# A change to a kernel

A Trainium2 kernel in raw Bass. Each change is traced through the code before it is run; then its result is given, and at the end why.

## The inputs

From the reference program:

~~~python
D_MODEL = 1024
BATCH = 1
SEQ = 2048
DEPTH = 1
DEC_BATCH = 8
DEC_SEQ = 4
PAST_LEN = 2048
PAGE_SIZE = 128
W_GROUP = D_MODEL // 4
D_MIX = 4 * W_GROUP
N_HEADS = 4
HEAD_DIM = W_GROUP // N_HEADS
N_IN_COLS = 9 * W_GROUP
CONV_A = 4
CONV_B = 3
RGLRU_C = 8.0
POOL_WINDOWS = (2, 4, 8, 16)
POOL_BUF = max(POOL_WINDOWS) - 1
POOL_GROUP = W_GROUP // len(POOL_WINDOWS)
D_FF = 4 * D_MODEL
Q_BLOCK = 128
SB_BIAS_INIT = -7.0
ALPHA = (2.0 * DEPTH) ** 0.25
BETA = (8.0 * DEPTH) ** -0.25
LN_EPS = 1e-5
kernel_name = "hybrid_parallel_heads_decode_step"
~~~

The reference program's inputs, by name, type and shape:

~~~text
x_prompt: float32 [1, 2048, 1024]
x_sample: float32 [8, 4, 1024]
cache_k: float32 [1, 160, 128, 4, 64]
cache_v: float32 [1, 160, 128, 4, 64]
state_rglru_h: float32 [1, 8, 256]
state_conv_a: float32 [1, 8, 3, 256]
state_conv_b: float32 [1, 8, 2, 256]
state_pool: float32 [1, 8, 15, 256]
page_table: int32 [8, 16]
ln_in_g: float32 [1024]
ln_in_b: float32 [1024]
w_in: float32 [1, 1024, 2304]
conv_a_w: float32 [1, 4, 256]
conv_a_b: float32 [1, 256]
lru_wa: float32 [1, 4, 64, 64]
lru_ba: float32 [1, 256]
lru_wx: float32 [1, 4, 64, 64]
lru_bx: float32 [1, 256]
lru_lambda: float32 [1, 256]
conv_b_w: float32 [1, 3, 256]
sb_bias: float32 [1, 4]
pool_w: float32 [1, 4, 64, 64]
pool_scale: float32 [1, 256]
w_out: float32 [1, 1024, 1024]
ln1_g: float32 [1, 1024]
ln1_b: float32 [1, 1024]
w_ff1: float32 [1, 1024, 4096]
w_ff2: float32 [1, 4096, 1024]
ln2_g: float32 [1, 1024]
ln2_b: float32 [1, 1024]
~~~

## The kernel

This version passes the check below. Parts that the changes do not touch are left out, as marked.

~~~python
from contextlib import ExitStack, contextmanager
import numpy as np
import concourse.bass as bass
from concourse import mybir
F32 = mybir.dt.float32
F32R = mybir.dt.float32r
I32 = mybir.dt.int32
ACT = mybir.ActivationFunctionType
ALU = mybir.AluOpType
P = 128
D = 1024
KT = D // P
# ... lines 13 to 16 left out
BLK = 416
NB = TOK // BLK
ROW = 104
NR = BLK // ROW
NC_IN = 18
FT = 32
HF = FT // 2
NN = 8
D1 = 4
PRO = KT + NN
SA_, SB_ = 0, HF - NN
SC_ = SB_ + HF
SD_ = SC_ + HF
SE_ = SD_ + D1
SD2 = SE_ + KT
SN_ = SD2 + HF - D1
STEPS = SN_ + NN
LAST = STEPS - KT - NN
TOTAL = PRO + (NB - 1) * STEPS + LAST
HD = 64
NH = 4
PAGE = 128
NPG = 16
PAST = NPG * PAGE
RING = 4
QT = SEQ // P
AHEAD = 2
# ... lines 44 to 49 stand in the diff
WINDOWS = (2, 4, 8, 16)
XA, GA, XB, GB, GC, Q, K, V, XP = range(9)
ORDER = [(g, c) for g in (XA, GA, XB, GC, GB, XP, K, V, Q) for c in (0, 1)]
AT = {gc: n for n, gc in enumerate(ORDER)}
K0 = AT[K, 0]
PCW, PCB, PBA, PBX, PLAM, PBW, PSC, PINV, NPV = 0, 4, 5, 6, 7, 8, 11, 12, 13
SO_H, SO_A, SO_B, SO_P = 0, 1 + DECB, 1 + DECB + BUFA * (1 + DECB), 1 + DECB + (BUFA + BUFB) * (1 + DECB)
SO_N = (1 + DECB) * (1 + BUFA + BUFB + BUFP)
NATB = NR * NB
XFB = NB * KT // 2
CONST_ALL = 16 * 18
def ext_of(tile, halo):
    a = SEQ + halo
    return tile[:, a:a + DECB * (halo + DECT)].rearrange("p (b t) -> p b t", b=DECB)
def new_of(tile):
    return tile[:, SEQ:TOK].rearrange("p (b t) -> p b t", b=DECB)
def ext_at(tile, halo):
    a = LASTW + halo
    return tile[:, a:a + DECB * (halo + DECT)].rearrange("p (b t) -> p b t", b=DECB)
def tile_of(t, k):
    return t[:, bass.ds(k, 1), :].rearrange("p o t -> p (o t)")
def rev(ap):
    return ap[:, ::-1]
def base_of(b):
# ... lines 74 to 104 left out
CH = SEQ // CHW
# ... lines 106 to 144 left out
def p_slot(p):
    return p if p < GRP else SLOT_OF.get(p, p % 2)
def last_p_step(p):
    return P_AT[p, NB - 1] if (p, NB - 1) in P_AT else P_AT[p, NB - 2]
def freed_by(p):
    return FREED.get(p, p - 2)
def p_taus(j, half):
    tau = 2 * (j - 78) + 1 + half
    return [tau] if 0 <= tau < ALONE else []
V_AT_STEP = {78: 0, 81: 1, 83: 2}
V_AT_SLOT = {24: 3, 40: 4, 60: 5, 80: 6, 110: 7}
def v_made(h, a):
    return 2 * a + h // 2
def v_tiles_done(tau):
    return len(V_AT_STEP) + len([t for t in V_AT_SLOT if t < tau])
TOPS = [t for t in range(N_UNITS) if SETS[t // 4][0] == SETS[t // 4][2]]
def last_bank(half, m):
    if half == 0:
        return (N_P + N_STEPS - 3 + m) % 3
    return last_bank(0, m - 1) if m else 3
def unit(t):
    v, i = divmod(t, 4)
    c, h, a = SETS[v]
    return v, i, CHW if a < c else (i + 1) * P, a == c
def build(nc, x_all, w_all, pvec, lnp, rows2, gates_a, gates_x, poolw, sbh, sbr, masks, ident_d, ck, cv, ptab,
          st_h, st_a, st_b, st_p, y_out, kv_out, so_out):
    ctx = ExitStack()
# ... lines 172 to 177 stand in the diff
        x1_d = nc.dram_tensor("x1_scratch", (KT, P, TOK), F32, kind="Internal").ap()
        vt_d = nc.dram_tensor("v_scratch", (CH, 2, P, 2, 4 * P), F32, kind="Internal").ap()
        y_d = nc.dram_tensor("mixed_scratch", (KT, P, TOK), F32, kind="Internal").ap()
# ... lines 181 to 188 stand in the diff
        hs = sb("hs", [P, 2, DECB])
        bias_h = sb("bias_h", [P, NH + 1])
        nbias_h = sb("nbias_h", [P, NH + 1])
        bn = sb("bn", [P, 4, 2, 6])
        mv = sb("mv", [P, 4, 2])
        var = sb("var", [P, 4])
        std = sb("std", [P, 4])
        rstd = sb("rstd", [P, 4])
        nmr = sb("nmr", [P, 4])
        gsel = sb("gsel", [P, 2, 3, P])
        lam = sb("lam", [P, 2, 8])
# ... lines 200 to 213 stand in the diff
                ax = sb("a_x", [P, 2, LASTW + BUFA + DECB * (BUFA + DECT)], F32, f)
                ag = sb("a_gate", [P, 2, BLK], F32, f)
                axc = sb("a_conv", [P, 2, BLK], F32, f)
                ar = sb("a_r", [P, BLK], F32, f)
                ai = sb("a_i", [P, BLK], F32, f)
                aq = sb("a_root", [P, BLK], F32, f)
                at = sb("a_t", [P, BLK], F32, f)
                ah_ = sb("a_state", [P, 2, BLK], F32, f)
                bx = sb("b_x", [P, BUFB + BLK], F32, f)
                bc = sb("b_c", [P, BUFB + BLK], F32, f)
                bg = sb("b_gate", [P, BLK], F32, f)
                bu = sb("b_u", [P, LASTW + BUFB + DECB * (BUFB + DECT)], F32, f)
                bo = sb("b_out", [P, BLK], F32, f)
                dx = sb("d_x", [P, 2, LASTW + BUFP + DECB * (BUFP + DECT)], F32, f)
                d1 = sb("d_sum_a", [P, LASTW + BUFP + DECB * (BUFP + DECT)], F32, f)
                d2 = sb("d_sum_b", [P, LASTW + BUFP + DECB * (BUFP + DECT)], F32, f)
# ... lines 230 to 236 stand in the diff
        def x_hi(b):
            return xearly[:, b, 0, :, :] if b < 2 else xlate[:, b - 2, 0, :, :]
        def x_lo(b):
            return xearly[:, b, 1, :, :] if b < 2 else xlate[:, b - 2, 1, :, :]
        def x_full(b, k, n=1):
            t = xf2 if b < NB - 1 and k >= 4 else xf
            return t[:, k % 4:k % 4 + n, :] if n > 1 else t[:, k % 4, :]
        def x_rows(b):
            return rows_b if b % 2 else rows_a
# ... lines 246 to 258 stand in the diff
            hh = sb("h_hi", [P, KT, BLK], F32R, e)
            hl = sb("h_lo", [P, KT, BLK], F32R, e)
            hf = sb("h_full", [P, 2, BLK], F32, e)
            ptb = sb("ptb", [1, DECB * NPG], I32, e)
            sb("behind_ptb", [P, 2 * BLK - P], F32, e)
            with ExitStack() as e4:
                khl = sb("k_hi_lo", [P, 2, 2, CHW], F32R, e4)
                vmk = sb("v_made", [P, 2, 4, P], F32R, e4)
                vhl = sb("v_hi_lo", [P, 4, P], F32R, e4)
# ... lines 268 to 274 stand in the diff
                sS = sb("s_sample", [P, PAST + SMP], F32, e4)
                kqs = sb("qkv_sample", [P, 6, SMP], F32, e4)
                knw = sb("k_new_hi_lo", [P, 2, 2, SMP], F32R, e4)
                vnw = sb("v_new_hi_lo", [SMP, 2, 2 * P], F32R, e4)
                wnw = sb("w_new_hi_lo", [SMP, DECB, 32], F32R, e4)
                sel = sb("row_pairs", [P, 2, 4, 8], F32, e4)
# ... lines 281 to 295 stand in the diff
            ytm = sb("y_low_part", [HD, CHW], F32, e)
            ych = sb("y_head", [HD, CHW], F32, e)
            with ExitStack() as e3:
                nat3 = sb("nat3", [P, NR, D], F32, e3)
            with ExitStack() as e3:
                pg = sb("pages", [P, RING, 4 * 2 * P], F32, e3)
# ... lines 302 to 310 stand in the diff
        s_xin, s_t1st = [sem("xin_in_a"), sem("xin_in_b")], [sem(f"x1_stored{n}") for n in range(4)]
        s_ve, s_std, s_nmr = sem("var_made"), sem("std_made"), sem("nmr_made")
        s_nat, s_natv = sem("tile_normalised"), sem("tile_normalised_by_vector")
        s_root = sem("root_tried")
        s_xr0 = [sem(f"first_rows_in{n}") for n in range(NR)]
        s_bt = sem("back_transposed")
        s_xh, s_xl = sem("x_hi_made"), sem("x_lo_made")
        s_pst, s_ev1 = sem("proj_step_done"), sem("proj_evacuated")
        s_stg = [sem(f"stage_stored{n}") for n in range(STG)]
        s_act, s_dve = sem("act_own"), sem("dve_own")
        s_ain = [sem("a_inputs_in0"), sem("a_inputs_in1")]
        s_bin = sem("b_inputs_in")
        s_din = [sem("d_inputs_in0"), sem("d_inputs_in1")]
        s_hin = sem("lru_states_in")
        s_mzero = sem("gate_weights_zeroed")
        s_axc, s_agp, s_agev, s_aact, s_amade = sem("a_conv_made"), sem("a_gates_done"), sem("a_gates_evacuated"), sem("a_act_done"), sem("ya_made")
        s_bmade = sem("yb_made")
        s_dmean, s_dgp, s_dev = sem("d_mean_made"), sem("d_product_done"), sem("yd_made")
        s_mst = [sem("ya_stored"), sem("yb_stored"), sem("yd_stored")]
        s_lam = sem("lambda_step")
        s_sodone = sem("states_collected")
        s_bm = sem("bmask_made")
        s_pt = sem("page_table_in")
        s_kqs = sem("sample_qkv_in")
# ... lines 335 to 344 left out
        s_kin2, s_khi, s_klo = sem("k_in"), sem("k_hi_made"), sem("k_lo_made")
# ... lines 346 to 378 left out
        def page_loads(eng, u):
# ... lines 380 to 382 left out
            ids = [eng.value_load(ptb[0:1, b * NPG + c * 4 + g:b * NPG + c * 4 + g + 1], min_val=0, max_val=cv.shape[0] - 1)
# ... lines 384 to 386 left out
            for g, page in enumerate(ids):
                eng.dma_start(pg[:, u % RING, g * 2 * P:(g + 1) * 2 * P], src[bass.ds(page, 1)].rearrange("o p n -> p (o n)")).then_inc(
# ... lines 389 to 408 left out
        block = ctx.enter_context(nc.Block())
        @block.sync
        def _(sp):
# ... lines 412 to 415 left out
            def load_raw(p):
                if p >= 2:
                    sp.wait_ge(s_wl, p - 1)
                sp.dma_start(raw[:, p % 2, :], w_all[AT[PORD[p]] if p < NC_IN else p]).then_inc(s_raw[p % 2], 16)
# ... lines 420 to 475 left out
            def load_weights(n):
                sp.wait_ge(s_wl, n + (NC_IN - 1))
                sp.dma_start(raw[:, n % 2, :], w_all[tile_at(n)]).then_inc(s_raw[n % 2], 16)
            def stored(g, half, c):
                if c < 2:
                    for d in range(c * CHW // BLK, (c * CHW + CHW - 1) // BLK + 1):
                        j = P_AT[P_OF[g, half], d]
                        sp.wait_ge(s_stg[j % STG], 16 * (j // STG + 1))
            def load_q(w):
                c, h = divmod(w, NH)
                stored(Q, h // 2, c)
                rows = proj_d[AT[Q, h // 2], HD * (h % 2):HD * (h % 2) + HD, c * CHW:(c + 1) * CHW]
# ... lines 488 to 491 left out
            def load_k(v):
                c, h, a = SETS[v]
                stored(K, h // 2, a)
                rows = kv_out[h // 2, HD * (h % 2):HD * (h % 2) + HD, a * CHW:(a + 1) * CHW]
# ... lines 496 to 499 left out
            def load_v_rows(m):
# ... lines 501 to 507 left out
                sp.dma_start(rows, kv_out[2 + pair, :, a * CHW:(a + 1) * CHW]).then_inc(s_vin2, 16)
# ... lines 509 to 518 left out
            def attention(tau):
# ... lines 520 to 529 left out
                if tau % 4 == 3 and (tau - 7) // 4 in FINAL:
# ... lines 531 to 533 left out
                    sp.dma_start(y_d[4 + h // 2, HD * (h % 2):HD * (h % 2) + HD, c * CHW:(c + 1) * CHW], ych[:, :]).then_inc(s_yc_st, 16)
# ... lines 535 to 642 left out
        def _(pe):
            def turn_back(b, k):
                if k == 0:
                    pe.wait_ge(s_nat, NR * (b + 1))
                    pe.wait_ge(s_natv, 2 * (b + 1))
                if k >= 4 or b:
                    pe.wait_ge(s_xfd if k % 2 else s_xfa, b * 4 + (k - 4) // 2 + 1)
                for j in range(NR):
                    ins = pe.transpose(PS[:, 4 + k % 4, j * ROW:(j + 1) * ROW], x_rows(b)[0:ROW, j, k * P:(k + 1) * P],
                                       ident[0:ROW, 0:ROW])
                ins.then_inc(s_bt, 1)
            def project(j, amid=(), turned=()):
                p, b = P_STEPS[j]
                pe.wait_ge(s_wl, p + 1)
                if j >= 3:
                    pe.wait_ge(s_ev1, j - 2)
                out = PS[:, j % 3, 0:BLK]
                for k in range(KT):
                    if p == 0:
                        pe.wait_ge(s_xl, b * KT + k + 1)
                    if k == KT // 2:
                        if j in V_AT_STEP:
                            turn_v(V_AT_STEP[j])
                        for tau in amid:
# ... lines 667 to 673 stand in the diff
                ins.then_inc(s_pst, 1)
            pe.wait_ge(s_const, 32)
            for k in range(KT):
                turn_back(0, k)
            for b in range(NB):
                for p in range(GRP):
                    if 0 < b < NB - 1 and p >= 2:
                        for k in range(4 * p - 8, 4 * p - 4):
                            turn_back(b + 1, k)
                    if b == 0 and p == 3:
                        for k in range(4):
                            turn_back(1, k)
                    project(b * GRP + p, turned=range(4, KT) if b == 0 and p == 3 else ())
            def a_gates(n):
                pe.wait_ge(s_axc, n + 1)
                for what in (0, 1):
                    if n:
                        pe.wait_ge(s_agev, 2 * n - 1 + what)
                    pe.matmul(PS[:, 6 + what, 0:BLK], gsel[:, n // NB, what, :], axc[:, n % 2, :], start=True, stop=True).then_inc(s_agp, 1)
            def d_product(n):
                pe.wait_ge(s_dmean, n + 1)
                if n:
                    pe.wait_ge(s_dev, n)
# ... lines 697 to 724 left out
            def weigh(v):
# ... lines 726 to 730 left out
                for j in range(4):
                    first = j * P if a == c else 0
                    pe.matmul(PS[:, 3, first:CHW], vhl[:, j, :], wth[:, j, first:CHW], start=(a == c and j == 0), stop=False)
                    ins = pe.matmul(PS[:, 3, first:CHW], vhl[:, j, :], wtl[:, j, first:CHW], start=False, stop=(a == 0 and j == 3))
# ... lines 735 to 748 left out
            def q_window(b, hp):
                return qw[:, (2 * b + hp) * P:(2 * b + hp + 1) * P]
# ... lines 751 to 776 left out
            def sample_scores(u):
# ... lines 778 to 781 left out
                for hp in range(2):
                    for part in range(2):
                        ins = pe.matmul(PS[:, 3, :], q_window(b, hp), ghl[:, u % 2, part, hp * CHW:(hp + 1) * CHW],
# ... lines 785 to 849 left out
            def dense(n, groups=range(KT)):
                kind, b, q, i = step_at(n)
                if 0 in groups:
                    pe.wait_ge(s_wl, n + (NC_IN + 1))
                    if n >= 3:
                        free_bank(n - 3)
                    else:
                        pe.wait_ge(s_ev1, N_P - 2 + n)
                order = KORD if kind == "out" or (kind == "up" and q == 3 and i == KT - 1) else range(KT)
                mh_, ml_ = (hh, hl) if kind == "down" else (ah, al)
                if kind == "late":
                    mh_, ml_ = x_hi(NB - 1), x_lo(NB - 1)
                out = PS[:, (N_P + n) % 3, 0:BLK]
                for g in groups:
                    k = order[g]
                    if b == 3 and n >= base_of(3) and g == 4:
                        sample(n - base_of(3), 1)
                    if n == KT and g == 2:
                        pe.wait_ge(s_oev, KT)
                        second_half(xr, 0)
                    if n == KT + 1 and g == 4:
                        norm1_back(0, range(4))
                    if i == 0:
                        if kind == "down":
                            pe.wait_ge(s_hl, b * FT + q * KT + k + 1)
                        elif kind == "up" and q == 0:
# ... lines 876 to 882 stand in the diff
                    if kind == "up" and q == 3 and i == KT - 1 and b < NB - 1 and g in (1, 3, 5):
                        ins.then_inc(s_afree, 1)
                if KT - 1 in groups:
                    ins.then_inc(s_step, 1)
            def last_tiles(half):
                for m in range(3):
                    n = N_STEPS - 3 + m
                    if half == 0:
                        pe.wait_ge(s_wl, n + (NC_IN + 1))
                        free_bank(n - 3)
                    cols = slice(2 * ROW * half, 2 * ROW * half + 2 * ROW)
                    if half and m:
                        pe.wait_ge(s_hev, m)
                    out = PS[:, last_bank(half, m), cols]
                    for k in range(KT):
# ... lines 898 to 904 stand in the diff
                    ins.then_inc(s_hstep, 1)
            def forward(src, e, j, lnb):
                for k in range(KT):
                    bank = 4 + 2 * (j % 2) + k // 4
                    ins = pe.transpose(PS[0:ROW, bank, (k % 4) * P:(k % 4 + 1) * P], src[:, k, j * ROW:(j + 1) * ROW], ident[:, :])
                ins.then_inc(s_ft, 1)
            def first_half(src):
                for j in range(NR):
                    for k in range(4):
                        ins = pe.transpose(PS[0:ROW, 4 + j, k * P:(k + 1) * P], src[:, k, j * ROW:(j + 1) * ROW], ident[:, :])
                    ins.then_inc(s_fh, 1)
            def second_half(src, done, js=range(NR)):
                for j in js:
                    pe.wait_ge(s_fc, done + j + 1)
                    for k in range(4):
                        ins = pe.transpose(PS[0:ROW, 4 + j, k * P:(k + 1) * P], src[:, 4 + k, j * ROW:(j + 1) * ROW], ident[:, :])
                    ins.then_inc(s_ft, 1)
            def norm1_row(b, j):
                if j == 0:
                    pe.wait_ge(s_oev, (b + 1) * KT)
                    if b == NB - 1:
                        pe.wait_ge(s_yse, 4)
                if j >= 2:
# ... lines 928 to 982 left out
                        norm2_row(b - 1, ROWS2.index(r))
                    if b >= 1 and r == 8:
                        pe.wait_ge(s_row, b * NR)
                    if b == 3:
                        sample(r, 0)
                if n in SLOT_AT:
                    attention(SLOT_AT[n])
                if n == 0:
                    for groups in (range(6), range(6, KT)):
                        for m in range(3):
                            dense(m, groups)
                elif 2 < n < N_STEPS - 3:
                    dense(n)
            last_tiles(0)
            last_tiles(1)
            pe.wait_ge(s_hev, 6)
            second_half(acc, NR, (2, 3))
        @block.scalar
        def _(act):
            own = Tally(act, s_act)
            def split_hi(p):
                act.wait_ge(s_raw[p % 2], 16 * (p // 2 + 1))
                if p >= 4:
# ... lines 1006 to 1012 stand in the diff
                act.wait_ge(s_ve, b + 1)
                act.activation(std[0:ROW, :], var[0:ROW, :], ACT.Sqrt).then_inc(s_std, 1)
            def block_norm(b):
                act.wait_ge(s_nmr, b + 1)
                for j in (0, 2):
                    row = x_rows(b)[0:ROW, j, :]
                    act.activation(row, row, ACT.Identity, bias=nmr[0:ROW, j:j + 1], scale=rstd[0:ROW, j:j + 1]).then_inc(s_nat, 2)
            def block_back(b, ks):
                for k in ks:
                    if k % 2 == 0:
                        act.wait_ge(s_bt, b * KT + k + 1)
                        place_free(act, s_xl, b, k)
                        act.activation(x_full(b, k), PS[:, 4 + k % 4, 0:BLK], ACT.Identity, bias=ln_gb[:, 1, k:k + 1],
                                       scale=ln_gb[:, 0, k:k + 1]).then_inc(s_xfa, 1)
                        wait_apart(act, s_xfa, b * 4 + k // 2 + 1)
                    else:
                        act.wait_ge(s_xfd, b * 4 + k // 2 + 1)
                    act.activation(x_hi(b)[:, k, :], x_full(b, k), ACT.Copy).then_inc(s_xh, 1)
            def put_out(j):
                act.wait_ge(s_pst, j + 1)
                if j >= STG:
                    act.wait_ge(s_stg[j % STG], 16 * (j // STG))
                act.activation(stage[:, j % STG, :], PS[:, j % 3, 0:BLK], ACT.Copy).then_inc(s_ev1, 1)
# ... lines 1036 to 1077 left out
            def d_act(n):
# ... lines 1079 to 1081 left out
                act.activation(d6[:, :], PS[:, 5, 0:BLK], ACT.Copy, bias=0.0, scale=pv[:, n // NB, PSC:PSC + 1]).then_inc(s_dev, 1)
            def round_q(w):
# ... lines 1084 to 1086 left out
                act.activation(qs[:, w % 2, :], qst[:, :], ACT.Copy).then_inc(s_qhi, 1)
            def round_k(v):
# ... lines 1089 to 1091 left out
                act.activation(khl[:, v % 2, 0, :], kst[:, :], ACT.Copy).then_inc(s_khi, 1)
            def round_v(m):
                act.wait_ge(s_vtr, m + 1)
                act.activation(vmk[:, :, :, 0:HD], PS[:, 4, :].rearrange("p (j h d) -> p h j d", h=2, d=HD), ACT.Copy).then_inc(s_vhi, 1)
# ... lines 1096 to 1108 left out
            def round_w(t):
# ... lines 1110 to 1113 left out
                nj = w // P
                act.activation(wth[:, 0:nj, i * P:(i + 1) * P], PS[:, 5 + 2 * (t % 2), 0:w].rearrange("p (j q) -> p j q", q=P),
                               ACT.Copy).then_inc(s_wth, 1)
            def low_part(w):
                act.wait_ge(s_av, FINAL[w] + 1)
                if w:
                    act.wait_ge(s_yc, w)
                act.activation(ytm[:, :], PS[HD:P, 3, :], ACT.Copy).then_inc(s_ylow, 1)
            def attention(tau):
                if 2 <= tau < N_UNITS + 2:
                    round_w(tau - 2)
                if tau < N_UNITS:
                    sigmoids(tau)
                if tau % 4 == 1 and (tau + 3) // 4 in FIRST:
                    round_q(FIRST.index((tau + 3) // 4))
                if tau % 4 == 2 and (tau + 2) // 4 < N_SETS:
                    round_k((tau + 2) // 4)
                if tau in V_AT_SLOT:
                    round_v(V_AT_SLOT[tau])
                if tau % 4 == 2 and (tau - 6) // 4 in FINAL:
                    low_part(FINAL.index((tau - 6) // 4))
            def hi_ahead(n):
                if n >= N_STEPS:
                    return
# ... lines 1138 to 1144 stand in the diff
                act.wait_ge(s_step, n + 1)
                if f >= 2:
                    act.wait_ge(s_hl, f - 1)
                if f == 0:
                    act.wait_ge(s_late, 32)
                act.activation(hf[:, f % 2, :], PS[:, (N_P + n) % 3, 0:BLK], ACT.Relu).then_inc(s_r, 1)
                wait_apart(act, s_r, f + 1)
                act.activation(hf[:, f % 2, :], hf[:, f % 2, :], ACT.Square).then_inc(s_hf, 1)
                wait_apart(act, s_hf, f + 1)
                act.activation(hh[:, i, :], hf[:, f % 2, :], ACT.Copy).then_inc(s_hh, 1)
            def late_out(i):
                act.wait_ge(s_step, KT + i + 1)
                act.activation(stage[:, i, :], PS[:, (N_P + KT + i) % 3, 0:BLK], ACT.Copy).then_inc(s_lev, 1)
            def split_y(b, g):
                k = KORD[2 * g]
                act.wait_ge(s_yin2 if k == 4 else s_yin, 16 * (b + 1) if k == 4 else 32 * (b + 1))
                if b:
                    if g < 3:
                        act.wait_ge(s_afree, (b - 1) * 3 + g + 1)
                    else:
                        act.wait_ge(s_step, base_of(b - 1) + 56)
                act.activation(ah[:, k:k + 2, :], yin[:, k:k + 2, :], ACT.Copy).then_inc(s_yh, 1)
            def row_std(e):
# ... lines 1168 to 1177 left out
            def half_copies(done):
                for j in range(NR):
                    act.wait_ge(s_fh, done + j + 1)
                    act.activation(nat3[0:ROW, j, 0:512], PS[0:ROW, 4 + j, :], ACT.Copy).then_inc(s_fc, 1)
# ... lines 1182 to 1193 left out
            def norm1_back(b, ks):
                for k in ks:
# ... lines 1196 to 1202 left out
                    act.activation(ah[:, k, :], xr[:, k, :], ACT.Copy).then_inc(s_xh, 1)
            def norm2_std(b, j):
                row_std(NR * min(2 * b + 2, 2 * NB - 1) + j)
            def z_low(e):
# ... lines 1207 to 1213 left out
                w = SMP if e < 2 else CHW
                at_ = half * SMP if e < 2 else 0
                act.activation(zlow[HD * half:HD * half + HD, 0:w], PS[HD - HD * half:P - HD * half, 3, at_:at_ + w], ACT.Copy).then_inc(s_zlow, 1)
            def sample_sigmoids(c):
                act.wait_ge(s_zadd, 2 if c < 0 else 4 + 2 * c)
                cols = slice(PAST, PAST + SMP) if c < 0 else slice(c * CHW, (c + 1) * CHW)
                w = SMP if c < 0 else CHW
                act.activation(sS[:, cols], zS[:, 0:w], ACT.Sigmoid, bias=bias_h[:, NH:NH + 1], scale=HD ** -0.5)
                act.activation(nS[:, cols], zS[:, 0:w], ACT.Sigmoid, bias=nbias_h[:, NH:NH + 1], scale=-HD ** -0.5).then_inc(s_sns, 1)
            def pages_hi(u):
# ... lines 1224 to 1231 left out
                act.activation(ghl[:, u % 2, 0, :], src, ACT.Copy).then_inc(s_ghi, 1)
            def sample_w_hi(k):
                act.wait_ge(s_wsT, k + 1)
                if k == 0:
                    act.activation(wnw[:, :, 0:16], PS[0:SMP, 5, 0:P].rearrange("p (b r) -> p b r", r=16), ACT.Copy)
                t = 4 * (3 - k)
                act.activation(wsp[:, t:t + 4, :, 0:16], PS[:, 4 + 2 * (k % 2), :].rearrange("p (j b r) -> p j b r", b=DECB, r=16),
                               ACT.Copy).then_inc(s_wsh, 1)
            def sample_rows(b):
                act.wait_ge(s_vac, b + 1)
                act.activation(yrow[32 * (b % 4):32 * (b % 4) + 32, b // 4, :], PS[0:32, 3 + 3 * (b % 2), 0:2 * P], ACT.Copy).then_inc(s_yrow, 1)
            def sample(r):
                if r == K_AT - 1:
                    act.wait_ge(s_vnt, 1)
                    act.activation(vnw[:, 0, :], PS[0:SMP, 4, 0:2 * P], ACT.Copy).then_inc(s_vnh, 1)
# ... lines 1247 to 1313 left out
                if n == KT + 1:
                    norm1_back(0, range(4))
                if n == PRE:
                    norm1_back(0, range(4, KT))
                if n == N_STEPS - 3:
                    act.wait_ge(s_out, 16 * NR * (NB - 1))
                    half_copies(NR)
                if b >= 0 and n < N_STEPS:
                    if b < NB - 1 and r == 55:
                        for g in range(3):
                            split_y(b + 1, g)
                    if b < NB - 1 and r in (65, 67):
                        norm1_rows(b + 1, (r - 65, r - 64))
                    if b < NB - 1 and r in (69, 70, 71):
                        norm1_back(b + 1, (2 * r - 138, 2 * r - 137))
                    if b >= 1 and r == 0:
                        norm1_back(b, (6, 7))
                    if b >= 1 and r in ROWS2:
                        norm2_std(b - 1, ROWS2.index(r))
            for js in ((0, 1), (2, 3)):
                act.wait_ge(s_ve, NB + NR * (2 * NB - 1) + js[1] + 1)
                act.activation(std[0:ROW, js[0]:js[1] + 1], var[0:ROW, js[0]:js[1] + 1], ACT.Sqrt).then_inc(s_std, 2)
        @block.vector
        def _(dve):
# ... lines 1338 to 1344 stand in the diff
                for j in range(NR):
                    if b == 0:
                        dve.wait_ge(s_xr0[j], 16)
                    for h in range(2):
                        ins = dve.bn_stats(bn[0:ROW, j, h, :], x_rows(b)[0:ROW, j, h * 512:(h + 1) * 512])
                own.up(ins)
                own.sync()
                if b:
                    dve.wait_ge(s_nmr, b)
                for j in range(NR):
                    ins = dve.bn_aggr(mv[0:ROW, j, :], bn[0:ROW, j, :, :])
                own.up(ins)
                own.sync()
                if b:
                    dve.wait_ge(s_std, b)
                dve.tensor_scalar(var[0:ROW, :], mv[0:ROW, :, 1], EPS, None, ALU.add).then_inc(s_ve, 1)
            def block_nmr(b):
                dve.wait_ge(s_std, b + 1)
                if b:
                    dve.wait_ge(s_nat, NR * b)
                own.up(dve.reciprocal(rstd[0:ROW, :], std[0:ROW, :]))
                own.sync()
                dve.scalar_tensor_tensor(out=nmr[0:ROW, :], in0=mv[0:ROW, :, 0], scalar=-1.0, in1=rstd[0:ROW, :], op0=ALU.mult,
                                         op1=ALU.mult).then_inc(s_nmr, 1)
# ... lines 1369 to 1372 left out
            def block_back(b, ks):
                for k in ks:
                    if k % 2:
# ... lines 1376 to 1379 left out
                        for d in (k - 1, k):
                            dve.wait_ge(s_xh, b * KT + d + 1)
                            dve.tensor_tensor(x_lo(b)[:, d, :], x_full(b, d), x_hi(b)[:, d, :].bitcast(F32), ALU.subtract).then_inc(s_xl, 1)
# ... lines 1383 to 1432 left out
            def conv(dst, src, b, c, col, taps, halo, bias):
                n0 = parts(b)
                for j in range(taps):
                    pairs = [(dst[:, 0:n0], src[:, j:j + n0])]
                    if b == NB - 1:
                        pairs.append((dst[:, n0:BLK].rearrange("p (b t) -> p b t", b=DECB),
# ... lines 1439 to 1501 left out
            def d_mix(n):
# ... lines 1503 to 1528 left out
                for rows, t in ((low, d1), (high, d2)):
                    own.up(dve.scalar_tensor_tensor(out=d5[rows, 0:n0], in0=t[rows, BUFP:BUFP + n0], scalar=pv[rows, c, PINV:PINV + 1],
                                                    in1=x[rows, BUFP:BUFP + n0], op0=ALU.mult, op1=ALU.subtract))
                    if b == NB - 1:
                        own.up(dve.scalar_tensor_tensor(out=d5[rows, n0:BLK].rearrange("p (b t) -> p b t", b=DECB),
                                                        in0=ext_at(t, BUFP)[rows][:, :, BUFP:], scalar=pv[rows, c, PINV:PINV + 1],
                                                        in1=ext_at(x, BUFP)[rows][:, :, BUFP:], op0=ALU.mult, op1=ALU.subtract))
                own.sync()
                if b == 0:
# ... lines 1538 to 1541 left out
                    op(dve.tensor_tensor(d5[:, 0:16], d5[:, 0:16], x[:, BUFP:BUFP + 16], ALU.subtract))
                dve.sem_inc(s_dmean, 1)
            def round_q(w):
                dve.wait_ge(s_qhi, w + 1)
                dve.tensor_tensor(qs[HD:P, w % 2, :], qst[HD:P, :], qs[HD:P, w % 2, :].bitcast(F32), ALU.subtract).then_inc(s_qlo, 1)
            def round_k(v):
                dve.wait_ge(s_khi, v + 1)
                dve.tensor_tensor(khl[:, v % 2, 1, :], kst[:, :], khl[:, v % 2, 0, :].bitcast(F32), ALU.subtract).then_inc(s_klo, 1)
            def round_v(m):
                dve.wait_ge(s_vhi, m + 1)
                dve.tensor_tensor(vmk[:, :, :, HD:P], PS[:, 4, :].rearrange("p (j h d) -> p h j d", h=2, d=HD),
                                  vmk[:, :, :, 0:HD].bitcast(F32), ALU.subtract).then_inc(s_vlo, 1)
# ... lines 1554 to 1566 left out
            def round_w(t):
                v, i, w, top = unit(t)
                dve.wait_ge(s_wth, t + 1)
                nj = w // P
                dve.tensor_tensor(wtl[:, 0:nj, i * P:(i + 1) * P], PS[:, 5 + 2 * (t % 2), 0:w].rearrange("p (j q) -> p j q", q=P),
                                  wth[:, 0:nj, i * P:(i + 1) * P].bitcast(F32), ALU.subtract).then_inc(s_wtl, 1)
            def head(w):
                dve.wait_ge(s_ylow, w + 1)
                if w:
                    dve.wait_ge(s_yc_st, 16 * w)
                dve.tensor_tensor(ych[:, :], ytm[:, :], PS[0:HD, 3, :], ALU.add).then_inc(s_yc, 1)
            def attention(tau):
                if 1 <= tau < N_UNITS + 1:
                    mult(tau - 1)
                if 2 <= tau < N_UNITS + 2:
                    round_w(tau - 2)
                if tau % 4 == 1 and (tau + 3) // 4 in FIRST:
                    round_q(FIRST.index((tau + 3) // 4))
                if tau % 4 == 2 and (tau + 2) // 4 < N_SETS:
                    round_k((tau + 2) // 4)
                if tau in V_AT_SLOT:
                    round_v(V_AT_SLOT[tau])
                if tau % 4 == 3 and (tau - 7) // 4 in FINAL:
                    head(FINAL.index((tau - 7) // 4))
            def lo_ahead(n):
# ... lines 1592 to 1598 stand in the diff
                ps = PS[:, (N_P + n) % 3, 0:BLK]
                if kind == "out":
                    if o == 0:
                        dve.wait_ge(s_x1in, 16 * (b + 1))
                    dve.scalar_tensor_tensor(out=xr[:, o, :], in0=xr[:, o, :], scalar=ALPHA, in1=ps, op0=ALU.mult,
                                             op1=ALU.add).then_inc(s_oev, 1)
                elif q == 0:
                    if o == 0 and b:
                        dve.wait_ge(s_ft, NR * (2 * b + 1))
                    dve.scalar_tensor_tensor(out=acc[:, o, :], in0=xr[:, o, :], scalar=ALPHA, in1=ps, op0=ALU.mult,
                                             op1=ALU.add).then_inc(s_fev, 1)
                else:
                    dve.tensor_tensor(acc[:, o, :], acc[:, o, :], ps, ALU.add).then_inc(s_fev, 1)
            def hidden_lo(n):
                kind, b, q, i = step_at(n)
                f = b * FT + q * KT + i
                dve.wait_ge(s_hh, f + 1)
                dve.tensor_tensor(hl[:, i, :], hf[:, f % 2, :], hh[:, i, :].bitcast(F32), ALU.subtract).then_inc(s_hl, 1)
            def split_y(b, g):
                k = KORD[2 * g]
                dve.wait_ge(s_yh, b * 4 + g + 1)
                dve.tensor_tensor(al[:, k:k + 2, :], yin[:, k:k + 2, :], ah[:, k:k + 2, :].bitcast(F32), ALU.subtract).then_inc(s_yl, 1)
            def row_var(e):
                j = e % NR
# ... lines 1623 to 1663 left out
            def last_rows(js, between):
# ... lines 1665 to 1674 left out
                for j in js:
                    for half in range(2):
                        row = nat3[0:ROW, j, half * 512:half * 512 + 512]
                        src = PS[0:ROW, 4 + j, :] if half else row
                        own.up(dve.scalar_tensor_tensor(out=row, in0=src, scalar=mv[0:ROW, j, 0:1],
                                                        in1=gb2[0:ROW, 0, half * 512:half * 512 + 512], op0=ALU.subtract, op1=ALU.mult))
# ... lines 1681 to 1701 left out
            def norm1_back(b, ks):
# ... lines 1703 to 1707 left out
                for k in ks:
                    dve.wait_ge(s_xh, (NB + b) * KT + k + 1)
                    dve.tensor_tensor(al[:, k, :], xr[:, k, :], ah[:, k, :].bitcast(F32), ALU.subtract).then_inc(s_xl, 1)
            def norm2_row(b, j):
# ... lines 1712 to 1718 left out
                op(dve.scalar_tensor_tensor(out=row, in0=PS[0:ROW, bank:bank + 2, :].rearrange("p a b -> p (a b)"),
                                            scalar=mv[0:ROW, j, 0:1], in1=gb2[0:ROW, 0, :], op0=ALU.subtract, op1=ALU.mult))
                dve.scalar_tensor_tensor(out=row, in0=row, scalar=rstd[0:ROW, j:j + 1], in1=gb2[0:ROW, 1, :], op0=ALU.mult,
                                         op1=ALU.add).then_inc(s_row, 1)
            def sample_new(part):
                if part == 0:
                    dve.wait_ge(s_kqs, 96)
                    op(dve.memset(qw[:, :].bitcast(F32), 0.0))
                def window(half, h, part):
                    rows = slice(HD * (h % 2), HD * (h % 2) + HD)
                    a = (2 * 4 * half + h // 2) * P + h * DECT + HD * (half ^ part)
                    return qw[rows, a:a + 4 * 272].rearrange("p (b s) -> p b s", s=272)[:, :, 0:DECT]
# ... lines 1731 to 1738 left out
                if part == 2:
                    for half in range(2):
                        for h in range(NH):
                            dve.tensor_tensor(window(half, h, 1), q_rows(half, h), window(half, h, 0).bitcast(F32), ALU.subtract).then_inc(s_qw, 1)
                    op(dve.tensor_copy(knw[:, 0, :, :], kqs[:, 2:4, :]))
                    dve.tensor_tensor(knw[:, 1, :, :], kqs[:, 2:4, :], knw[:, 0, :, :].bitcast(F32), ALU.subtract).then_inc(s_kn, 1)
                    ones = ident[:, :].rearrange("p (b h q s) -> p h q b s", b=4, h=2, q=2)
                    own.up(dve.tensor_tensor(sel[:, :, :, :], ones[:, 0], ones[:, 1], ALU.add))
            def v_new_lo():
                dve.wait_ge(s_vnh, 1)
                dve.tensor_tensor(vnw[:, 1, :], PS[0:SMP, 4, 0:2 * P], vnw[:, 0, :].bitcast(F32), ALU.subtract).then_inc(s_vnl, 1)
            def z_add(e):
                half = e % 2
                rows = slice(HD * half, HD * half + HD)
                w = SMP if e < 2 else CHW
# ... lines 1754 to 1758 left out
            def pages_lo(u):
                dve.wait_ge(s_ghi, u + 1)
                src = PS[:, 4 + 2 * (u % 2):6 + 2 * (u % 2), :].rearrange("p a b -> p (a b)") if u < 32 else pg[:, u % RING, :]
                dve.tensor_tensor(ghl[:, u % 2, 1, :], src, ghl[:, u % 2, 0, :].bitcast(F32), ALU.subtract).then_inc(s_glo, 1)
            def sample_scan(k):
                dve.wait_ge(s_sns, 5)
                first, last = (3 - k) * CHW, (4 - k) * CHW if k else PAST + SMP
# ... lines 1766 to 1776 left out
            def sample_w_lo(k):
                dve.wait_ge(s_wsh, k + 1)
                if k == 0:
                    own.up(dve.tensor_tensor(wnw[:, :, 16:32], PS[0:SMP, 5, 0:P].rearrange("p (b r) -> p b r", r=16),
                                             wnw[:, :, 0:16].bitcast(F32), ALU.subtract))
                t = 4 * (3 - k)
                dve.tensor_tensor(wsp[:, t:t + 4, :, 16:32], PS[:, 4 + 2 * (k % 2), :].rearrange("p (j b r) -> p j b r", b=DECB, r=16),
                                  wsp[:, t:t + 4, :, 0:16].bitcast(F32), ALU.subtract).then_inc(s_wsl, 1)
# ... lines 1785 to 1987 left out
def _channels(a):
    a = np.moveaxis(a, -1, 0)
    return np.ascontiguousarray(a.reshape((2, P) + a.shape[1:]))
def kernel(**inputs):
# ... lines 1992 to 2004 left out
    lnp = np.stack([f[k].reshape(KT, P) for k in ("ln_in_g", "ln_in_b", "ln1_g", "ln1_b")]).transpose(2, 0, 1)
    rows2 = np.broadcast_to(np.stack([f["ln2_g"][0], f["ln2_b"][0]]), (P, 2, D))
# ... lines 2007 to 2011 left out
    n_pool = f["cache_k"].shape[1]
# ... lines 2013 to 2027 left out
    args = [nc.dram_tensor(k, a.shape, mybir.dt.from_np(a.dtype), kind="ExternalInput").ap() for k, a in arrays.items()]
# ... lines 2029 to 2047 left out
~~~

## The check

Each version is built for the chip and then run in the instruction-level simulator with its race detector on. The run must end, and the outputs must be finite and agree with the reference within bounds. A version can fail by a data race, a semaphore race, a deadlock, NaN or inf, wrong values, a read of memory that it has not written, or a refusal by the build. The simulator fills memory that was never written with NaN and refuses most reads of bytes that still belong to an earlier tile.

## Change 1, to the kernel above

~~~diff
--- before.py
+++ after.py
@@ -44,6 +44,12 @@
 ZB = 3
 CHW = 512
 ALPHA = 2.0 ** 0.25
+LINES = 256
+HALF = KT // 2 * P
+ODD = 2 * HALF + BLK * 4 % LINES // 4
+WT = ODD + 2 * HALF
+X_AT = 128
+W_AT = (128, 192, 0)
 EPS = 1e-5
 RC = 8.0
 BUFA, BUFB, BUFP = 3, 2, 15
@@ -172,6 +178,11 @@
     with ctx:
         def sb(name, shape, dt=F32, stack=ctx):
             return stack.enter_context(nc.sbuf_tensor(name, shape, dt))
+        def sb_at(name, shape, dt, mod, stack=ctx):
+            short = (mod - (nc.sbuf_base + 31) // 32 * 32) % LINES
+            if short:
+                sb(f"before_{name}", [P, short // 4], F32, stack)
+            return sb(name, shape, dt, stack)
         def sem(name):
             return ctx.enter_context(nc.semaphore(name))
         proj_d = nc.dram_tensor("proj_scratch", (NC_IN, P, TOK), F32, kind="Internal").ap()
@@ -181,8 +192,7 @@
         PS = ctx.enter_context(nc.psum_tensor("PS", [P, 8, 512], F32))
         ident = sb("ident", [P, P])
         raw = sb("w_raw", [P, 2, KT * P])
-        wh = sb("w_hi", [P, 2, KT * P], F32R)
-        wl = sb("w_lo", [P, 2, KT * P], F32R)
+        whl = [sb_at(f"w_hi_lo_{n}", [P, WT], F32R, W_AT[n]) for n in range(2)]
         pv = sb("pv", [P, 2, NPV])
         ln_gb = sb("ln_gb", [P, 4, KT])
         mask = sb("mask", [P, DECT + 32])
@@ -200,14 +210,11 @@
         so = sb("so", [P, 2, SO_N])
         bmask = sb("bmask", [P, DECB, DECT])
         with ExitStack() as e1:
-            xlate = sb("x_late", [P, NB - 2, 2, KT, BLK], F32R, e1)
+            xlate = sb_at("x_late", [P, NB - 2, 2, KT, BLK], F32R, X_AT, e1)
             stage = sb("stage", [P, STG, BLK], F32, e1)
             xearly = sb("x_early", [P, 2, 2, KT, BLK], F32R, e1)
             with ExitStack() as f:
-                whp = [sb("w_hi_2", [P, KT * P], F32R, f)]
-                wlp = [sb("w_lo_2", [P, KT * P], F32R, f)]
-                whp.append(sb("w_hi_3", [P, KT * P], F32R, f))
-                wlp.append(sb("w_lo_3", [P, KT * P], F32R, f))
+                whl += [sb_at("w_hi_lo_2", [P, WT], F32R, W_AT[2], f), sb_at("w_hi_lo_3", [P, WT], F32R, W_AT[0], f)]
                 rows_a = sb("rows_a", [P, NR, D], F32, f)
                 xf = sb("x_full", [P, 4, BLK], F32, f)
             with ExitStack() as f:
@@ -230,7 +237,7 @@
                 d5 = sb("d_mean", [P, BLK], F32, f)
                 d6 = sb("d_out", [P, BLK], F32, f)
         with ExitStack() as e1:
-            sb("x2_and_x3", [P, 2, 2, KT, BLK], F32, e1)
+            sb_at("x2_and_x3", [P, 2, 2, KT, BLK], F32, X_AT, e1)
             rows_b = sb("rows_b", [P, NR, D], F32, e1)
             sb("behind_rows_b", [P, P], F32, e1)
             xf2 = sb("x_full_2", [P, 4, BLK], F32, e1)
@@ -246,13 +253,13 @@
         def wp_hi(p):
             if p >= NC_IN:
                 return w_hi(p - NC_IN)
-            return wh[:, p_slot(p), :] if p_slot(p) < 2 else whp[p_slot(p) - 2][:, :]
+            return whl[p_slot(p)], 0
         def wp_lo(p):
             if p >= NC_IN:
                 return w_lo(p - NC_IN)
-            return wl[:, p_slot(p), :] if p_slot(p) < 2 else wlp[p_slot(p) - 2][:, :]
+            return whl[p_slot(p)], 1
         with ExitStack() as e:
-            ah = sb("a_hi", [P, KT, BLK], F32R, e)
+            ah = sb_at("a_hi", [P, KT, BLK], F32R, X_AT, e)
             al = sb("a_lo", [P, KT, BLK], F32R, e)
             xr = sb("x_residual", [P, KT, BLK], F32, e)
             acc = sb("mlp_sum", [P, KT, BLK], F32, e)
@@ -268,7 +275,7 @@
                 qs = sb("q_hi_lo", [P, 2, CHW], F32R, e4)
                 nP = sb("n_prompt", [P, 5, CHW + 1], F32, e4)
                 sP = sb("s_prompt", [P, 3, CHW], F32, e4)
-                wth = sb("wT_hi", [P, 4, CHW], F32R, e4)
+                wth = sb_at("wT_hi", [P, 4, CHW], F32R, X_AT, e4)
                 wtl = sb("wT_lo", [P, 4, CHW], F32R, e4)
             with ExitStack() as e4:
                 ghl = sb("pages_hi_lo", [P, 2, 2, 4 * 2 * P], F32R, e4)
@@ -281,15 +288,14 @@
                 ycs = sb("ycs", [P, 2, SMP], F32, e4)
                 with ExitStack() as e5:
                     nS = sb("n_sample", [P, PAST + SMP + 1], F32, e5)
-                    qw = sb("q_windows", [P, 2368], F32R, e5)
+                    qw = sb_at("q_windows", [P, 2368], F32R, X_AT, e5)
                     zS = sb("z_sample", [P, CHW], F32, e5)
                     zlow = sb("z_low_part", [P, CHW], F32, e5)
                 with ExitStack() as e5:
                     wsp = sb("wT_sample", [P, NPG, DECB, 32], F32R, e5)
                     yrow = sb("y_rows", [P, 2, 2 * P], F32, e5)
             sb("x0_and_x1", [P, 2, 2, KT, BLK], F32, e)
-            whc = sb("w_hi_c", [P, KT * P], F32R, e)
-            wlc = sb("w_lo_c", [P, KT * P], F32R, e)
+            wc = sb_at("w_hi_lo_c", [P, WT], F32R, W_AT[2], e)
             gb2 = sb("gb2", [P, 2, D], F32, e)
             kst = sb("k_rows", [P, CHW], F32, e)
             qst = sb("q_rows", [P, CHW], F32, e)
@@ -302,9 +308,16 @@
             with ExitStack() as e3:
                 yin = sb("y_block", [P, KT, BLK], F32, e3)
         def w_hi(n):
-            return wh[:, n % 3 - 1, :] if n % 3 else whc[:, :]
+            return whl[n % 3 - 1] if n % 3 else wc, 0
         def w_lo(n):
-            return wl[:, n % 3 - 1, :] if n % 3 else wlc[:, :]
+            return whl[n % 3 - 1] if n % 3 else wc, 1
+        def halves(w):
+            return bass.AP(w[0], w[1] * HALF, [[WT, P], [ODD, 2], [P, KT // 2], [1, P]])
+        def raw_halves(n):
+            return raw[:, n % 2, :].rearrange("p (k h c) -> p h k c", h=2, c=P)
+        def w_at(w, k):
+            a = w[1] * HALF + k % 2 * ODD + k // 2 * P
+            return w[0][:, a:a + P]
         s_const = sem("const_in")
         s_raw = [sem("raw_in0"), sem("raw_in1")]
         s_wh, s_wl = sem("w_hi_made"), sem("w_lo_made")
@@ -667,7 +680,7 @@
                             attention(tau)
                         for d in turned:
                             turn_back(1, d)
-                    w_h, w_l = wp_hi(p)[:, k * P:(k + 1) * P], wp_lo(p)[:, k * P:(k + 1) * P]
+                    w_h, w_l = w_at(wp_hi(p), k), w_at(wp_lo(p), k)
                     pe.matmul(out, w_h, x_hi(b)[:, k, :], start=(k == 0), stop=False)
                     pe.matmul(out, w_h, x_lo(b)[:, k, :], start=False, stop=False)
                     ins = pe.matmul(out, w_l, x_hi(b)[:, k, :], start=False, stop=(k == KT - 1))
@@ -876,7 +889,7 @@
                             pe.wait_ge(s_xl, (NB + b) * KT + k + 1)
                         elif kind == "out" and g % 2 == 0:
                             pe.wait_ge(s_yl, b * 4 + g // 2 + 1)
-                    w_h, w_l = w_hi(n)[:, k * P:(k + 1) * P], w_lo(n)[:, k * P:(k + 1) * P]
+                    w_h, w_l = w_at(w_hi(n), k), w_at(w_lo(n), k)
                     pe.matmul(out, w_h, mh_[:, k, :], start=(g == 0), stop=False)
                     pe.matmul(out, w_h, ml_[:, k, :], start=False, stop=False)
                     ins = pe.matmul(out, w_l, mh_[:, k, :], start=False, stop=(g == KT - 1))
@@ -898,7 +911,7 @@
                         if half and m == 0 and k == KT // 2:
                             pe.wait_ge(s_hev, 3)
                             second_half(acc, NR, (0, 1))
-                        w_h, w_l = w_hi(n)[:, k * P:(k + 1) * P], w_lo(n)[:, k * P:(k + 1) * P]
+                        w_h, w_l = w_at(w_hi(n), k), w_at(w_lo(n), k)
                         pe.matmul(out, w_h, hh[:, k, cols], start=(k == 0), stop=False)
                         pe.matmul(out, w_h, hl[:, k, cols], start=False, stop=False)
                         ins = pe.matmul(out, w_l, hh[:, k, cols], start=False, stop=(k == KT - 1))
@@ -1006,7 +1019,7 @@
                     act.wait_ge(s_pst, last_p_step(freed_by(p)) + 1)
                 if p == FIN + 1:
                     act.wait_ge(s_mst[0], 16 * 2 * NB)
-                act.activation(wp_hi(p), raw[:, p % 2, :], ACT.Copy).then_inc(s_wh, 1)
+                act.activation(halves(wp_hi(p)), raw_halves(p), ACT.Copy).then_inc(s_wh, 1)
             def norm(src, dst, j, col):
                 act.activation(dst, src, ACT.Identity, bias=nmr[0:ROW, col:col + 1], scale=rstd[0:ROW, col:col + 1]).then_inc(s_nat, 1)
             def block_std(b):
@@ -1138,7 +1151,7 @@
                 if n >= 3:
                     act.wait_ge(s_step, n - 2)
                 act.wait_ge(s_raw[n % 2], 16 * (NC_IN // 2 + 1 + n // 2))
-                act.activation(w_hi(n), raw[:, n % 2, :], ACT.Copy).then_inc(s_wh, 1)
+                act.activation(halves(w_hi(n)), raw_halves(n), ACT.Copy).then_inc(s_wh, 1)
             def hidden(n):
                 kind, b, q, i = step_at(n)
                 f = b * FT + q * KT + i
@@ -1338,7 +1351,7 @@
             own = Tally(dve, s_dve)
             def split_lo(p):
                 dve.wait_ge(s_wh, p + 1)
-                dve.tensor_tensor(wp_lo(p), raw[:, p % 2, :], wp_hi(p).bitcast(F32), ALU.subtract).then_inc(s_wl, 1)
+                dve.tensor_tensor(halves(wp_lo(p)), raw_halves(p), halves(wp_hi(p)).bitcast(F32), ALU.subtract).then_inc(s_wl, 1)
             def block_var(b):
                 if b:
                     dve.wait_ge(s_xin[b % 2], 16 * NR * (b // 2 + b % 2))
@@ -1592,7 +1605,7 @@
                 if n >= N_STEPS:
                     return
                 dve.wait_ge(s_wh, n + (NC_IN + 1))
-                dve.tensor_tensor(w_lo(n), raw[:, n % 2, :], w_hi(n).bitcast(F32), ALU.subtract).then_inc(s_wl, 1)
+                dve.tensor_tensor(halves(w_lo(n)), raw_halves(n), halves(w_hi(n)).bitcast(F32), ALU.subtract).then_inc(s_wl, 1)
             def result(n):
                 kind, b, q, o = step_at(n)
                 dve.wait_ge(s_step, n + 1)
~~~

### Trace

1. Hunks in order.
- Constants: LINES, HALF, ODD, WT, X_AT, W_AT.
- `sb_at`: a filler buffer that brings the next address to a residue mod 256.
- `wh`/`wl` become `whl`, two tiles of [P, WT].
- `xlate` through `sb_at`; `whp`/`wlp` become `whl[2]`, `whl[3]`.
- `x2_and_x3`, `ah`, `wth`, `qw` through `sb_at`; `whc`/`wlc` become `wc`.
- `wp_hi`, `wp_lo`, `w_hi`, `w_lo` return (tensor, part); `halves`, `raw_halves`, `w_at` are new.
- Three PE sites, two ACT splits and two DVE splits use them. No semaphore line changes.

2. Layout of one tile. HALF = 4*128 = 512. `BLK * 4 % LINES // 4` = 1664 % 256 // 4 = 32, so ODD = 1056 and WT = 2080. Hi even is 0..511, lo even 512..1023, hi odd 1056..1567, lo odd 1568..2079. `w_at` at part 0, k=0 gives 0; at part 0, k=5 gives 1056+256 = 1312; at part 1, k=7 gives 512+1056+384 = 1952, ending at 2080 = WT. All lie inside. Columns 1024..1055 are never written; are they read? No `w_at` range touches them.

3. Do the writers put k where the PE looks? `raw_halves` splits columns as (k h c) with h=2, c=128: raw column = 256k+128h+c, so h is the parity of the old k. `halves` has `[ODD, 2], [P, KT // 2], [1, P]` in order h, k, c: element (h,k) lands at part*512 + h*1056 + k*128. Old k=5 is h=1, k=2: 1056+256 = 1312, as in step 2. Values agree.

4. Legality. The partition step of `halves` is WT, one row of a [P, WT] tensor, which is what the Trainium skill asks of dim 0 (SBUF page); later steps stay within 2080. There are three free dims. `round_v` already gives `dve.tensor_tensor` and `act.activation` three free dims with `"p (j h d) -> p h j d"`, and the skill lists the tensor-tensor layout as three 3-D patterns. SBUF inputs start at partition 0. The tuple `whl[n % 3 - 1] if n % 3 else wc, 0` parses as (conditional, 0), so n=0 gives `wc`, n=1 `whl[0]`, n=2 `whl[1]`, the same slots as before.

5. Ordering of one weight tile. ACT writes hi after the unchanged `act.wait_ge(s_step, n - 2)`; DVE waits `s_wh` and writes lo; PE waits `s_wl`. Hi and lo now interleave in one tensor, but those accesses form one chain, so even whole-tile ranges are ordered.

6. Addresses. With the base at 0 mod 256: ident 512, raw to 8704; pad 128, `whl[0]` 8832..17152; pad 192, `whl[1]` 17344..25664. Then pv 128, ln_gb 128, mask 160, hs 64, biases 64, bn 192, mv 32, four of 32, gsel 3072, lam 64, so 1536, bmask 128: 31360, which is 128 mod 256. X_AT needs no pad. `xlate`, `x2_and_x3` and `ah` all start from this same base, so their overlay is kept whatever the pad.

7. Overlay of the early pair. `xlate` is 79872. In the other stack ah..hl is 79872, then hf 3328, ptb 512 and 2816: 86528. `x_early` meets `x0_and_x1` if stage is 6656, that is STG = 4; STG's line is left out, but the sizes are unchanged by the diff. Both then end 53248 later, at 128 mod 256, so `w_hi_lo_2` and `w_hi_lo_c` both take a 128 pad and coincide exactly.

8. Space. 31360 + 86528 + 53248 + 128 + wc 8320 + gb2 8192 + four of 2048 + nat3 16384 = 212352. The usable space is about 208 KiB (about 212,800), so a few hundred bytes remain. The mixer stack is 40832 by the listed shapes and the first `f` is 128+16640+16384+6656 = 39808; both are shorter than 41216. It fits on these numbers.

9. Inner pads. For `wth`: khl, vmk, vhl, qs 18432, nP 10272, sP 6144, pad 224, wth and wtl 16384: 51456, under 53248. For `qw`: 29568 + nS 8352 + pad 224 + 9472 + zS and zlow 4096 = 51712, also under. `qw` 38144..47616 still lies over `wth` and `wtl`, zS and zlow over `wtl`, `wsp` over nS and qw, `yrow` over qw and zS: the same pairs as before.

10. Shifts behind the weights, relative to the end of `x_early`. `whl[2]` 128..8448 and `whl[3]` 8448..16768 (its residue needs no pad). Mixer: axc 6880..10208, at 15200..16864, ah_ 16864..20192. Is a new mixer buffer under a weight tile? Before, `whl[2]`'s bytes met ax, ag, axc and `whl[3]`'s met axc through at; the sets are equal now. `rows_a` 16768..33152 newly meets d1 (from 33088) by 64 bytes. d1 already lay over `xf`, whose last block is filled from transposes of `rows_a`, so an order after `xf` covers `rows_a` too.

11. `kst` is now 16640..18688. New neighbours: the last 128 bytes of `whl[3]` and 160 bytes of ah_[1] (18528 on). ah_[1] already lay under `qst` (18432..20480), so the guard at attention's start must cover it if it covers both loads; those waits are left out. For `whl[3]`: slot 3's first use, p=3, ends before a_t may be written, since a_t lay over that tile before, and `kst` lay over a_t. A late reuse of slot 3 through SLOT_OF would be exposed; SLOT_OF is left out, and nothing printed shows such a reuse.

12. Other tail buffers: ytm 20736 meets bx and bc as before, ych 22784 bc and bg, the pages from 24832 bg onward; no new pair.

13. Weighing. Indices, values, waits and bytes all agree, and overlays coincide by construction. The riskiest new access is the `kst` load over the tail of `whl[3]`; it is closed by the chain slot 3, then a_t, then kst, unless a left-out table reuses slot 3. A race there is the only visible alternative; a pass is expected.

Verdict before the run: it passes the check (chance of passing: 80 in 100).

### Result

The version failed with a data race.

~~~text
RaceCondition: Single-core race (core 0)
WRITE(k_rows) without proper synchronization with prior op READ(w_hi_lo_3) which is PE instruction #2130, but this WRITE is only synchronized with PE instructions through #2097. The current op is SDMA packets on HWDGE queue of SP (qSPDynamicHW) engines 0,1,2,3,4,5,6,7,8,9,10,11,12,13,14,15 (#172 on engine 0).
Prior Instruction I-5896 :  PE Matmult out=[dt.float32@PS_set+512:[[4096, 128], [1, 416]]] in=[dt.float32r@x_late_set+2912:[[19968, 128], [1, 416]], dt.float32r@w_hi_lo_3_set+1952:[[2080, 128], [1, 128]]] start_tensor_calc=False stop_tensor_calc=True tile_size=(128, 128) tile_position=(0, 0)  update:S[proj_step_done]++1
Current Instruction I-388 :  SP DMACopy wait:S[k_lo_made]>=2 out=[dt.float32@k_rows_set:[[512, 64], [1, 512]]] in=[dt.float32@kv_out_set+266240:[[2080, 64], [1, 512]]] queue=qSPDynamicHW mode=Copy oob_is_err=True cce_op=AluOpType.bypass single_packet=False ant_dge_precooked=False  update:S[k_in]+=16
~~~

## Trying a fix

Step 11 names it: `kst` at 16640..18688 covers the last 128 bytes of `w_hi_lo_3`, whose hunk grew it. PE #2130 reads from column 1952, columns 2048 to 2079 included; the `k_rows` load is ordered only through #2097. Slot 3 is likely reused.

~~~diff
--- before.py
+++ after.py
@@ -219,4 +219,5 @@
                 xf = sb("x_full", [P, 4, BLK], F32, f)
             with ExitStack() as f:
+                sb("before_a_x", [P, 96], F32, f)
                 ax = sb("a_x", [P, 2, LASTW + BUFA + DECB * (BUFA + DECT)], F32, f)
                 ag = sb("a_gate", [P, 2, BLK], F32, f)
@@ -298,4 +299,5 @@
             wc = sb_at("w_hi_lo_c", [P, WT], F32R, W_AT[2], e)
             gb2 = sb("gb2", [P, 2, D], F32, e)
+            sb("before_k_rows", [P, 32], F32, e)
             kst = sb("k_rows", [P, CHW], F32, e)
             qst = sb("q_rows", [P, CHW], F32, e)
~~~

The 128-byte filler starts `kst` at 16768, where `w_hi_lo_3` ends. The tail then sits 384 bytes past its old place, so 384 bytes before `a_x` restore its old overlaps with the mixer, and those of `rows_a` and `xf`. The total becomes 212480 of about 212,800, with the mixer stack shorter at 41216. What remains is a fault in left-out lines or in the new interleaving of high and low parts; a pass is likely. Chance of passing: 86 in 100.

The patched version passed the check.

The run confirms that keeping `k_rows` clear of `w_hi_lo_3` removes the reported race; the patched version was not run on a chip. The patch cures the fault by placement, adds no wait, and keeps the whole change. It gives up 128 of the few hundred bytes left by step 8's count. The 384 bytes before `a_x` were not tested alone, so the run does not show that they were needed. The slot reuse stays an inference from the printed lines and the message, since the tables that set it are left out.

## Why change 1 failed

The deciding rule, from the message, is that a DMA write must be ordered after the matmuls that still read those bytes. No wait protected these lines before the change; placement did. Weight pairs 2 and 3 filled 16384 bytes, and `whc`, `wlc` and `gb2` summed to 16384 too, so `kst` began exactly behind them. The same missing order is a real hazard on a chip: the Trainium skill's overview calls unsynchronised access to one memory a hazard, and a K row landing early would replace weight bytes (not run).

The trace in hindsight. Step 11 computed the 128-byte overlap correctly, then closed it with "slot 3's first use, p=3, ends before a_t may be written". That holds only without a later use of slot 3, the exception the step itself named and then dismissed. The printed code spoke against it: `p_slot` sends later projections through `SLOT_OF`, and `split_hi` holds `if p == FIN + 1: act.wait_ge(s_mst[0], 16 * 2 * NB)`, a weight split waiting for all ya stores, which suggests a slot refilled over dead mixer buffers. `for tau in amid` with `2 * (j - 78) + 1 + half` likely runs attention inside the last projection steps. The chain through `a_t` therefore says nothing about a refilled tile. "Nothing printed shows such a reuse" was no ground to dismiss it, since these printed lines point to one. The bank fits too: with GRP = 4, which the four slots and the `p == 3` branch imply, slot 3's first-phase use on block 2 is j = 11, bank 2, while the read named writes `PS_set+512`, bank 1.

Step 13 repeated that closure. The 64-byte meeting of `rows_a` and d1 in step 10 was not the fault reported, and it is gone in the patched version: d1 now starts at 33472, while `rows_a` ends at 33152.

To carry over. When padding enlarges two overlaid allocation stacks by different amounts, check each boundary that met byte for byte: a gap there is harmless, but a new overlap needs an order between the uses of the two tiles. Test every new overlap against the last use of the earlier tile's bytes, refills included, not against its first use.
